# A change to a kernel

A Trainium2 kernel in raw Bass. Each change is traced through the code before it is run; then its result is given, and at the end why.

## The inputs

From the reference program:

~~~python
D_MODEL = 1024
BATCH = 1
SEQ = 2048
DEPTH = 1
CONV_WIDTH = 1024
CONV_KERNEL = 31
N_HEADS = 8
QK_NOPE_DIM = 128
QK_ROPE_DIM = 64
V_DIM = 128
Q_LORA_RANK = 256
KV_LORA_RANK = 256
ATTN_WIDTH = N_HEADS * V_DIM
ROPE_THETA = 10000.0
Q_BLOCK = 128
EPS = 1e-6
IN_SIZES = (
    CONV_WIDTH,
    CONV_WIDTH,
    CONV_WIDTH,
    Q_LORA_RANK,
    KV_LORA_RANK,
    QK_ROPE_DIM,
    ATTN_WIDTH,
    D_MODEL,
    D_MODEL,
)
IN_COLS = 3 * CONV_WIDTH + Q_LORA_RANK + KV_LORA_RANK + QK_ROPE_DIM + ATTN_WIDTH + 2 * D_MODEL
kernel_name = 'hybrid_conformer_mla_block'
_drawn_inputs = setup_inputs
def setup_inputs(seed: int = 0) -> dict:
    key = jax.random.key(seed)
    ks = jax.random.split(key, 24)
    f32 = jnp.float32
    def nrm(k, shape, fan_in, mult=1.0):
        return jax.random.normal(k, shape, f32) * (mult * fan_in ** -0.5)
    def gain(k, shape):
        return 1.0 + 0.02 * jax.random.normal(k, shape, f32)
    x = jax.random.normal(ks[0], (BATCH, SEQ, D_MODEL), f32)
    c = jax.random.normal(ks[1], (BATCH, D_MODEL), f32)
    offsets = jax.random.randint(ks[2], (BATCH, 1), 0, 2048, jnp.int32)
    positions = (offsets + jnp.arange(SEQ, dtype=jnp.int32)[None, :]).astype(jnp.int32)
    return {
        'x': x,
        'c': c,
        'positions': positions,
        'w_ada': nrm(ks[3], (DEPTH, D_MODEL, 3 * D_MODEL), D_MODEL, 0.5),
        'b_ada': 0.02 * jax.random.normal(ks[4], (DEPTH, 3 * D_MODEL), f32),
        'norm_w': gain(ks[5], (DEPTH, D_MODEL)),
        'w_in': nrm(ks[6], (DEPTH, D_MODEL, IN_COLS), D_MODEL),
        'conv_w': nrm(ks[7], (DEPTH, CONV_KERNEL, CONV_WIDTH), CONV_KERNEL),
        'conv_b': 0.02 * jax.random.normal(ks[8], (DEPTH, CONV_WIDTH), f32),
        'conv_ln_w': gain(ks[9], (DEPTH, CONV_WIDTH)),
        'conv_ln_b': 0.02 * jax.random.normal(ks[10], (DEPTH, CONV_WIDTH), f32),
        'w_conv_out': nrm(ks[11], (DEPTH, CONV_WIDTH, D_MODEL), CONV_WIDTH),
        'q_norm_w': gain(ks[12], (DEPTH, Q_LORA_RANK)),
        'w_uq': nrm(ks[13], (DEPTH, Q_LORA_RANK, N_HEADS * (QK_NOPE_DIM + QK_ROPE_DIM)), Q_LORA_RANK),
        'kv_norm_w': gain(ks[14], (DEPTH, KV_LORA_RANK)),
        'w_ukv': nrm(ks[15], (DEPTH, KV_LORA_RANK, N_HEADS * (QK_NOPE_DIM + V_DIM)), KV_LORA_RANK),
        'w_attn_out': nrm(ks[16], (DEPTH, ATTN_WIDTH, D_MODEL), ATTN_WIDTH),
        'w_out': nrm(ks[17], (DEPTH, D_MODEL, D_MODEL), D_MODEL),
        'final_norm_w': gain(ks[18], (D_MODEL,)),
    }
def setup_inputs(seed=0):
    import zlib
    import numpy as np
    out = dict(_drawn_inputs(seed))
    spreads = {}
    factors = {'b_ada': 8.0,
     'norm_w': 8.0,
     'conv_b': 28.959,
     'conv_ln_w': 39.264,
     'conv_ln_b': 39.882,
     'q_norm_w': 8.0,
     'w_uq': 5.661,
     'kv_norm_w': 8.0,
     'final_norm_w': 8.573}
    for name, (base, spread) in spreads.items():
        noise = np.random.default_rng([zlib.crc32(name.encode()), seed]).standard_normal(out[name].shape)
        drawn = base * np.exp(spread * noise) if base else spread * noise
        out[name] = __import__('jax').numpy.asarray(drawn.astype(out[name].dtype))
    for name, factor in factors.items():
        out[name] = (out[name] * factor).astype(out[name].dtype)
    return out
~~~

## The kernel

This version passes the check below. Parts that the changes do not touch are left out, as marked.

~~~python
from contextlib import ExitStack
import concourse.bass as bass
from concourse import mybir
ALU = mybir.AluOpType
ACT = mybir.ActivationFunctionType
AX = mybir.AxisListType
F32 = mybir.dt.float32
F32R = mybir.dt.float32r
BF16 = mybir.dt.bfloat16
I32 = mybir.dt.int32
P = 128
D = 1024
KT = D // P
S = 2048
TC = 512
NC_ = S // TC
TAPS = 31
H = 8
NOPE, ROPE, VD = 128, 64, 128
LAT = 256
LT = LAT // P
CONVW = 1024
C_VAL, C_GLU, C_AGATE = 0, CONVW, 2 * CONVW
C_CQ = 3 * CONVW
C_CKV = C_CQ + LAT
C_KPE = C_CKV + LAT
C_BGATE = C_KPE + ROPE
C_GA = C_BGATE + D
C_GB = C_GA + D
QH = NOPE + ROPE
KVH = NOPE + VD
EPS = 1e-6
NEG = -1e30
R_C, R_NORM, R_BADA, R_CONVB, R_LNW, R_LNB, R_QN, R_KVN, R_END = 0, 8, 16, 40, 48, 56, 64, 66, 68
def split3(pe, out, wh, wl, xh, xl, first, last):
    pe.matmul(out, wh, xh, start=first, stop=False)
    pe.matmul(out, wh, xl, start=False, stop=False)
    return pe.matmul(out, wl, xh, start=False, stop=last)
class Kernel:
    def __init__(self, nc, ctx, ins, out):
        self.nc, self.out = nc, out
        self.x, self.c, self.positions, self.freqs = ins["x"], ins["c"], ins["positions"], ins["freqs"]
        self.w_ada, self.b_ada, self.norm_w, self.w_in = ins["w_ada"], ins["b_ada"], ins["norm_w"], ins["w_in"]
        self.conv_w, self.conv_b = ins["conv_w"], ins["conv_b"]
        self.conv_ln_w, self.conv_ln_b = ins["conv_ln_w"], ins["conv_ln_b"]
        self.q_norm_w, self.kv_norm_w, self.w_uq, self.w_ukv = (
            ins["q_norm_w"], ins["kv_norm_w"], ins["w_uq"], ins["w_ukv"])
        self.w_conv_out, self.w_attn_out, self.w_out = ins["w_conv_out"], ins["w_attn_out"], ins["w_out"]
        self.final_norm_w = ins["final_norm_w"]
        dram = lambda n, s, d: nc.dram_tensor(n, s, d).ap()
        self.gate_dram = dram("gate_dram", [P, D], F32)
        self.ckv_dram = dram("ckv_dram", [2, P, LT, S], F32)
        self.kr_dram = dram("kr_dram", [2, ROPE, S], F32)
        self.trig_dram = dram("trig_dram", [P, S], F32)
        self.agate_dram = dram("agate_dram", [D, S], F32)
        self.bgate_dram = dram("bgate_dram", [D, S], F32)
        self.ga_dram = dram("ga_dram", [D, S], F32)
        self.gb_dram = dram("gb_dram", [D, S], F32)
        self.conv_dram = dram("conv_dram", [D, S], F32)
        self.qlat_dram = dram("qlat_dram", [NC_, P, 2, LT, TC], F32)
        self.v_dram = dram("v_dram", [H * P, S // P, VD], F32)
        self.attn_dram = dram("attn_dram", [D, S], F32)
        self.yb_dram = dram("yb_dram", [D, S], F32)
        self.merged_dram = dram("merged_dram", [D, S], F32)
        sb = lambda n, s, d: ctx.enter_context(nc.sbuf_tensor(n, s, d))
        self.ident = sb("ident", [P, P], F32)
        self.ident16 = sb("ident16", [P, P], BF16)
        self.mask = sb("mask", [P, P], BF16)
        self.mean_mat = sb("mean_mat", [P, P], F32)
        self.eps = sb("eps", [P, 1], F32)
        self.prm_t = sb("prm_t", [P, R_END], F32)
        self.taps_t = sb("taps_t", [P, KT * TAPS], F32)
        self.cact = sb("cact", [P, KT], F32)
        self.gate_col = sb("gate_col", [P, KT], F32)
# ... lines 75 to 81 stand in the diff
    with ExitStack() as ctx:
        sb = lambda n, s, d: ctx.enter_context(nc.sbuf_tensor(n, s, d))
        sem = lambda n: ctx.enter_context(nc.semaphore(n))
        prm = sb("prm", [R_END, P], F32)
        taps = sb("taps", [TAPS, D], F32)
        wada = [sb(f"wada{i}", [P, KT, WCOLS], F32) for i in range(W_SLOTS)]
        xs = [sb(f"xs{i}", [P, D], F32) for i in range(X_SLOTS)]
        sq = sb("sq", [P, D], BF16)
        ss = sb("ss", [P, TT], F32)
        full = [sb(f"full{i}", [P, TC], F32) for i in range(FULLS)]
        shift = sb("shift", [P, KT], F32)
        gain = sb("gain", [P, KT], F32)
        ps_par = ctx.enter_context(nc.psum_tensor("ps_par", [P, 512], F32))
        ps_ada = ctx.enter_context(nc.psum_tensor("ps_ada", [P, 2 * KT], F32))
        ps_x = ctx.enter_context(nc.psum_tensor("ps_x", [P, BANKS, TC], F32))
        row = wada[0][0:1].rearrange("p t n -> p (t n)")
# ... lines 98 to 103 stand in the diff
        x_in = [sem(f"x_in{g}") for g in range(NC_)]
        first_in = sem("first_in")
        consts = sem("consts")
        params_t = sem("params_t")
        params_sb = sem("params_sb")
        cact_done = sem("cact_done")
        ada_mm = sem("ada_mm")
        row_done = sem("row_done")
        ada_turned = sem("ada_turned")
        ada_vec = sem("ada_vec")
        sums_done = sem("sums_done")
        root_done = sem("root_done")
        rstd_done = sem("rstd_done")
        x_scaled = sem("x_scaled")
        x_turned = sem("x_turned")
        full_done = sem("full_done")
        hi_done = sem("hi_done")
        lo_done = sem("lo_done")
        rows = [(R_C, KT, k.c), (R_NORM, KT, k.norm_w), (R_BADA, 3 * KT, k.b_ada), (R_CONVB, KT, k.conv_b),
                (R_LNW, KT, k.conv_ln_w), (R_LNB, KT, k.conv_ln_b), (R_QN, LT, k.q_norm_w), (R_KVN, LT, k.kv_norm_w)]
        w_ada = k.w_ada.rearrange("o (t p) n -> p (o t) n", p=P)
        w_in = k.w_in.rearrange("o (t p) n -> p (o t) n", p=P)
        x_rows = k.x.rearrange("o (i p) d -> (o i) p d", p=P)
        with nc.Block() as block:
            @block.sync
            def _(sp):
                def ada(n):
                    if n >= W_SLOTS:
                        sp.wait_ge(ada_mm, n - W_SLOTS + 1)
                    sp.dma_start(wada[n % W_SLOTS][:], w_ada[:, :, n * WCOLS:(n + 1) * WCOLS]).then_inc(
                        wada_in[n % W_SLOTS], 16)
                def load_x(i):
                    if i >= REUSED:
                        sp.wait_ge(x_turned, KT * ((i - REUSED) // QB + 1))
                    elif i >= OWN:
                        sp.wait_ge(ada_mm, PIECES - W_SLOTS + 2 + (i - OWN) // 2)
                    sp.dma_start(x_at[i], x_rows[i]).then_inc(x_in[i // QB], 16)
                for r, n, src in rows:
                    sp.dma_start(prm[r:r + n, :], src.rearrange("o (t p) -> (o t) p", p=P)).then_inc(params_in, 16)
                sp.dma_start(taps[:], k.conv_w.rearrange("o t c -> (o t) c")).then_inc(params_in, 16)
                for n in range(W_SLOTS):
# ... lines 145 to 154 stand in the diff
                    load_x(i)
                sp.wait_ge(first_in, 32)
            @block.gpsimd
            def _(pool):
                pool.memset(k.ident[:], 0.0).then_inc(consts, 1)
                pool.memset(k.mask[:], 0.0).then_inc(consts, 1)
                pool.memset(k.mean_mat[:], 1.0 / D).then_inc(consts, 1)
                pool.memset(k.eps[:], EPS).then_inc(consts, 1)
                pool.wait_ge(consts, 4)
                pool.affine_select(out=k.ident[:], in_=k.ident[:], compare_op=ALU.not_equal, fill=1.0, base=0,
                                   pattern=[[-1, P]], channel_multiplier=1).then_inc(consts, 1)
                pool.affine_select(out=k.mask[:], in_=k.mask[:], compare_op=ALU.is_ge, fill=NEG, base=0,
                                   pattern=[[-1, P]], channel_multiplier=1).then_inc(consts, 1)
                pool.wait_ge(consts, 6)
                pool.tensor_copy(k.ident16[:], k.ident[:]).then_inc(consts, 1)
                for i in range(TT):
                    pool.wait_ge(rstd_done, i // QB + 1)
                    pool.tensor_scalar(x_at[i], x_at[i], ss[:, i:i + 1], 1.0,
                                       ALU.mult, ALU.mult).then_inc(x_scaled, 1)
            @block.scalar
            def _(act):
                act.wait_ge(params_sb, 1)
                act.activation(k.cact[:], k.prm_t[:, R_C:R_C + KT], ACT.Silu).then_inc(cact_done, 1)
                def roots(g):
                    act.wait_ge(x_in[g], 16 * QB)
                    for i in range(g * QB, (g + 1) * QB):
                        if i:
                            act.wait_ge(sums_done, i)
                        act.activation(sq[:], x_at[i], ACT.Square,
                                       accum_out=ss[:, i:i + 1]).then_inc(sums_done, 1)
                    s = ss[:, g * QB:(g + 1) * QB]
                    act.wait_ge(sums_done, (g + 1) * QB)
# ... lines 187 to 196 stand in the diff
                        n = g * KT + t
                        act.wait_ge(x_turned, n + 1)
                        if n >= FULLS:
# ... lines 200 to 207 stand in the diff
                dve.tensor_copy(k.prm_t[:], ps_par[:, 0:R_END]).then_inc(params_sb, 1)
                dve.tensor_copy(k.taps_t[:], ps_par[:, P:P + KT * TAPS]).then_inc(params_sb, 1)
                def invert(g):
                    s = ss[:, g * QB:(g + 1) * QB]
# ... lines 212 to 217 stand in the diff
                dve.tensor_tensor(gain[:], ps_ada[:, KT:2 * KT], k.prm_t[:, R_BADA + KT:R_BADA + 2 * KT],
# ... lines 219 to 225 stand in the diff
                    for t in range(KT):
                        n = g * KT + t
                        hi, lo = (a[:, t, g * TC:(g + 1) * TC] for a in (k.h_hi, k.h_lo))
                        dve.wait_ge(full_done, n + 1)
# ... lines 230 to 237 stand in the diff
                pe.wait_ge(params_in, 16 * (len(rows) + 1))
                pe.transpose(ps_par[:, 0:R_END], prm[:], k.ident[0:R_END, 0:R_END]).then_inc(params_t, 1)
                for t in range(KT):
                    mm = pe.transpose(ps_par[:, P + t * TAPS:P + (t + 1) * TAPS], taps[:, t * P:(t + 1) * P],
                                      k.ident[0:TAPS, 0:TAPS])
                mm.then_inc(params_t, 1)
                pe.wait_ge(cact_done, 1)
                for n in range(PIECES):
                    pe.wait_ge(wada_in[n % W_SLOTS], 16 * (n // W_SLOTS + 1))
                    for t in range(KT):
                        mm = pe.matmul(ps_x[0:1, n * WCOLS // TC, n * WCOLS % TC:n * WCOLS % TC + WCOLS], k.cact[:, t:t + 1],
                                       wada[n % W_SLOTS][:, t, :], start=(t == 0), stop=(t == KT - 1))
                    mm.then_inc(ada_mm, 1)
                for j in range(2 * KT):
                    if j % QB == 0:
                        pe.wait_ge(row_done, j // QB + 1)
                    mm = pe.transpose(ps_ada[:, j:j + 1], row[:, j * P:(j + 1) * P], k.ident[0:1, 0:1])
                    if j % KT == KT - 1:
                        mm.then_inc(ada_turned, 1)
                for g in range(NC_):
                    pe.wait_ge(x_scaled, QB * (g + 1))
                    for t in range(KT):
                        n = g * KT + t
                        if n >= BANKS:
                            pe.wait_ge(full_done, n - BANKS + 1)
                        for j in range(QB):
                            mm = pe.transpose(ps_x[:, n % BANKS, j * P:(j + 1) * P],
                                              x_at[g * QB + j][:, t * P:(t + 1) * P], k.ident[:])
                        mm.then_inc(x_turned, 1)
def ada_columns(pe, out, w, cact):
    for m in range(w.shape[2] // P):
        for t in range(KT):
            mm = pe.matmul(out[:, m:m + 1], w[:, t, m * P:(m + 1) * P], cact[:, t:t + 1],
                           start=(t == 0), stop=(t == KT - 1))
    return mm
def projection_phase(k):
    nc = k.nc
    PRE = 5
    PER = 6
    KINDS = ["glu", "val", "ga", "gb", "agate", "bgate"]
    COLS = {"glu": C_GLU, "val": C_VAL, "ga": C_GA, "gb": C_GB, "agate": C_AGATE, "bgate": C_BGATE}
    OUTS = {"ga": k.ga_dram, "gb": k.gb_dram, "agate": k.agate_dram, "bgate": k.bgate_dram}
    FUNC = {"glu": ACT.Sigmoid, "val": ACT.Copy, "ga": ACT.Sigmoid, "gb": ACT.Sigmoid,
            "agate": ACT.Silu, "bgate": ACT.Silu}
    PAD = TAPS - 1
    TWO_PI = 6.283185307179586
    C1 = 6.28125
    C2 = float(round((TWO_PI - C1) * 2.0 ** 20) / 2.0 ** 20)
    C3 = TWO_PI - C1 - C2
    MAGIC = 1.5 * 2.0 ** 23
    PI_BELOW = 3.1415925
    NORM = (R_QN, R_KVN)
    GCOLS = 128
    LAT_TILES = 2 * LT
    N_ANGLE = 9
    KPE_HALF = 2 * TC
    with ExitStack() as ctx:
        sb = lambda n, s, d: ctx.enter_context(nc.sbuf_tensor(n, s, d))
        sem = lambda n: ctx.enter_context(nc.semaphore(n))
        raw = k.raw
        wada = sb("wada_gate", [P, KT, GCOLS], F32)
        w_hi = [sb(f"w_hi{i}", [P, KT, P], F32R) for i in range(2)]
        w_lo = [sb(f"w_lo{i}", [P, KT, P], F32R) for i in range(2)]
        u = sb("u", [P, PAD + S], F32)
        acc = sb("acc", [P, S], F32)
        sg = sb("sg", [P, S], F32)
        lat = sb("lat", [P, LT, S], F32)
        stage = lat[:, LT - 1, :].rearrange("p (c n) -> p c n", c=NC_)
        part_hi = sb("part_hi", [P, LT, TC], F32R)
        part_lo = sb("part_lo", [P, LT, TC], F32R)
        freqs = sb("freqs", [P, 2], F32)
        halfpi = sb("halfpi", [P, 1], F32)
        ang, turns = u[:, PAD:], sg[:]
        kpe = lat[:, LT - 1, :]
        sq = acc[:].rearrange("p (i t n) -> p i t n", i=2, t=LT)
        ps = ctx.enter_context(nc.psum_tensor("ps_proj", [P, 2 * NC_, TC], F32))
        raw_in = [sem(f"raw_in{i}") for i in range(2)]
        hi_made = sem("w_hi_made")
        lo_made = sem("w_lo_made")
        chunk_mm = sem("chunk_mm")
# ... lines 318 to 334 left out
        part_hi_done, part_lo_done = sem("part_hi_done"), sem("part_lo_done")
# ... lines 336 to 353 left out
        with nc.Block() as block:
            @block.sync
            def _(sp):
# ... lines 357 to 361 left out
                def store_tile(dst, q_chunks):
                    sp.wait_ge(chunk_out, q_chunks + NC_)
                    sp.dma_start(dst, lat[:, LT - 1, :]).then_inc(stored, 16)
                for t in range(PRE):
# ... lines 366 to 374 left out
                    if t in (LT, 2 * LT):
                        for c in range(NC_):
                            n = (t // LT - 1) * NC_ + c
                            sp.wait_ge(part_lo_done, n + 1)
                            dst = (k.qlat_dram[c].rearrange("p h t n -> h p t n") if t == LT else
                                   k.ckv_dram[:, :, :, c * TC:(c + 1) * TC])
                            sp.dma_start(dst[0], part_hi[:].bitcast(F32)).then_inc(part_out, 16)
                            sp.dma_start(dst[1], part_lo[:].bitcast(F32)).then_inc(part_out, 16)
                for c in range(2):
                    sp.wait_ge(part_lo_done, 2 * NC_ + c + 1)
                    for h, part in enumerate((part_hi, part_lo)):
# ... lines 386 to 405 left out
            def _(act):
# ... lines 407 to 410 left out
                    act.activation(w_hi[slot][:], raw[slot][:], ACT.Copy).then_inc(hi_made, 1)
                split_hi(0, 0, 16, None)
                split_hi(1, 1, 16, None)
                pre_need = [16, 16, 32, 32, 80]
                act.wait_ge(filled, 1)
                act.wait_ge(angle_step, N_ANGLE)
                act.activation(ang[0:ROPE, :], ang[0:ROPE, :], ACT.Sin, bias=halfpi[0:ROPE, :]).then_inc(trig_done, 1)
                act.activation(ang[ROPE:P, :], ang[ROPE:P, :], ACT.Sin, scale=freqs[ROPE:P, 1:2]).then_inc(trig_done, 1)
                def square(n):
                    c = n % NC_
                    if n >= 2:
                        act.wait_ge(scaled, n - 1)
                    act.activation(sq[:, n % 2], lat[:, :, c * TC:(c + 1) * TC], ACT.Square).then_inc(squared, 1)
                for t in range(PRE):
                    for c in range(NC_):
                        x = lat[:, :, c * TC:(c + 1) * TC]
                        if t in (LT, 2 * LT):
                            n = (t // LT - 1) * NC_ + c
                            act.wait_ge(mean_mm, n + 1)
                            act.activation(sq[:, n % 2, 1, :], ps[:, NC_ + c, :], ACT.Sqrt, scale=D / LAT,
                                           bias=k.eps[:]).then_inc(rooted, 1)
                            act.wait_ge(scaled, n + 1)
                            if n:
                                act.wait_ge(part_out, 32 * n)
                            act.activation(part_hi[:], x, ACT.Copy).then_inc(part_hi_done, 1)
                            if c + 2 < NC_:
                                square(n + 2)
                        act.wait_ge(chunk_mm, t * NC_ + c + 1)
                        if t >= LT:
                            act.wait_ge(part_lo_done, ((t - LT) // LT) * NC_ + c + 1)
                        if t < LAT_TILES:
                            dst = lat[:, t % LT, c * TC:(c + 1) * TC]
                        else:
                            dst = stage[:, c, :]
                        act.activation(dst, ps[:, t % 2 * NC_ + c, :], ACT.Copy).then_inc(chunk_out, 1)
                        if t in (LT - 1, 2 * LT - 1) and c < 2:
                            act.wait_ge(chunk_out, t * NC_ + c + 1)
                            square(t // LT * NC_ + c)
                    n = t + 2
                    need = pre_need[n] if n < PRE else raw_count(0, n - PRE)
                    split_hi(n, n % 2, need, (t + 1) * NC_)
                for c in range(2):
                    act.wait_ge(kpe_step, 3)
                    act.wait_ge(part_out, 32 * (2 * NC_ + c))
                    act.activation(part_hi[0:ROPE].rearrange("p t n -> p (t n)"),
                                   kpe[0:ROPE, c * KPE_HALF:(c + 1) * KPE_HALF], ACT.Copy).then_inc(part_hi_done, 1)
                with act.Fori(0, H) as i:
                    n_stored = 0
                    for q, kind in enumerate(KINDS):
                        bank = (PRE + q) % 2 * NC_
                        for c in range(NC_):
                            act.wait_ge(chunk_mm, i * (PER * NC_) + ((PRE + q) * NC_ + c + 1))
                            if kind == "glu":
                                dst = sg[:, c * TC:(c + 1) * TC]
                                if c == 0:
                                    act.wait_ge(glu_used, i + 1)
                            elif kind == "val":
                                dst = u[:, PAD + c * TC:PAD + (c + 1) * TC]
                                if c == 0:
                                    act.wait_ge(conv_done, i + 1)
                            else:
                                dst = stage[:, c, :]
                                if c == 0:
                                    act.wait_ge(stored, i * (16 * len(OUTS)) + 16 * (1 + n_stored))
                            act.activation(dst, ps[:, bank + c, :], FUNC[kind]).then_inc(chunk_out, 1)
                        n_stored += kind in OUTS
                        j = i if q + 2 < PER else i + 1
                        split_hi(0, (PRE + q) % 2, raw_count(j, (q + 2) % PER),
                                 i * (PER * NC_) + (PRE + q + 1) * NC_)
            @block.gpsimd
            def _(pool):
                pool.memset(halfpi[:], TWO_PI / 4).then_inc(filled, 1)
                pool.memset(u[:, 0:PAD], 0.0).then_inc(filled, 1)
                pool.wait_ge(filled, 2)
                pool.sem_inc(glu_used, 1)
                def split_lo(n_made, slot):
                    pool.wait_ge(hi_made, n_made)
                    pool.tensor_tensor(w_lo[slot][:], raw[slot][:], w_hi[slot][:].bitcast(F32),
                                       ALU.subtract).then_inc(lo_made, 1)
                def gate_piece(n):
# ... lines 491 to 502 stand in the diff
                    for q, kind in enumerate(KINDS):
                        if kind == "ga":
                            pool.wait_ge(chunk_out, i * (PER * NC_) + (PRE + 2) * NC_)
                            pool.tensor_tensor(u[:, PAD:], u[:, PAD:], sg[:], ALU.mult).then_inc(glu_used, 1)
                        split_lo(i * PER + (PRE + q + 3), (PRE + q) % 2)
            @block.vector
            def _(dve):
                dve.wait_ge(pos_in, 32)
                cs = ang[0:ROPE, :]
                for n, angle in enumerate([
                        lambda: dve.tensor_copy(ang, kpe.bitcast(I32)),
                        lambda: dve.tensor_scalar(ang, ang, freqs[:, 0:1], None, ALU.mult),
                        lambda: dve.tensor_scalar(turns, ang, 1.0 / TWO_PI, MAGIC, ALU.mult, ALU.add),
                        lambda: dve.tensor_scalar(turns, turns, MAGIC, None, ALU.subtract),
                        lambda: dve.scalar_tensor_tensor(ang, turns, -C1, ang, ALU.mult, ALU.add),
                        lambda: dve.scalar_tensor_tensor(ang, turns, -C2, ang, ALU.mult, ALU.add),
                        lambda: dve.scalar_tensor_tensor(ang, turns, -C3, ang, ALU.mult, ALU.add),
                        lambda: dve.tensor_scalar(ang, ang, PI_BELOW, -PI_BELOW, ALU.min, ALU.max),
                        lambda: dve.scalar_tensor_tensor(cs, cs, -1.0, cs, ALU.mult, ALU.min)]):
                    if n:
                        dve.wait_ge(angle_step, n)
                    angle().then_inc(angle_step, 1)
                def sum_squares(n):
                    dve.wait_ge(squared, n + 1)
                    dve.tensor_tensor(sq[:, n % 2, 0, :], sq[:, n % 2, 0, :], sq[:, n % 2, 1, :],
                                      ALU.add).then_inc(summed, 1)
                def normalise(n):
                    a, c = divmod(n, NC_)
                    root = sq[:, n % 2, 1, :]
                    x = lat[:, :, c * TC:(c + 1) * TC]
                    dve.wait_ge(rooted, n + 1)
                    dve.reciprocal(root, root).then_inc(inverted, 1)
                    dve.wait_ge(inverted, n + 1)
                    for t in range(LT):
# ... lines 537 to 544 stand in the diff
                    dve.tensor_tensor(k.gate_col[:, c], ps[:, gate_bank(n), 0:GCOLS // P],
                                      k.prm_t[:, R_BADA + 2 * KT + c.start:R_BADA + 2 * KT + c.stop],
                                      ALU.add).then_inc(gate_read, 1)
                for a in range(2):
                    sum_squares(a * NC_)
                    gate_column(4 * a)
                    sum_squares(a * NC_ + 1)
                    gate_column(4 * a + 1)
                    for c in range(NC_):
                        normalise(a * NC_ + c)
                        if c + 2 < NC_:
                            sum_squares(a * NC_ + c + 2)
                        if c % 2:
                            gate_column(4 * a + 2 + c // 2)
                dve.wait_ge(trig_done, 2)
                dve.wait_ge(chunk_out, PRE * NC_)
                dve.tensor_tensor(turns[0:ROPE, :], kpe[ROPE:P, :], ang[ROPE:P, :], ALU.mult).then_inc(kpe_step, 1)
                dve.tensor_tensor(kpe[0:ROPE, :], kpe[0:ROPE, :], ang[0:ROPE, :], ALU.mult).then_inc(kpe_step, 1)
                dve.wait_ge(kpe_step, 2)
                dve.tensor_tensor(kpe[0:ROPE, :], kpe[0:ROPE, :], turns[0:ROPE, :], ALU.add).then_inc(kpe_step, 1)
                for c in range(2):
                    dve.wait_ge(part_hi_done, 2 * NC_ + c + 1)
                    dve.tensor_tensor(part_lo[0:ROPE].rearrange("p t n -> p (t n)"),
                                      kpe[0:ROPE, c * KPE_HALF:(c + 1) * KPE_HALF],
                                      part_hi[0:ROPE].rearrange("p t n -> p (t n)").bitcast(F32),
                                      ALU.subtract).then_inc(part_lo_done, 1)
                dve.sem_inc(conv_done, 1)
                dve.sem_inc(conv_out, 16)
                with dve.Fori(0, H) as i:
                    dve.wait_ge(glu_used, i + 2)
                    dve.wait_ge(conv_out, i * 16 + 16)
                    tap = lambda n: k.taps_t[:, bass.ds(i * TAPS + n, 1)]
                    dve.tensor_scalar(acc[:], u[:, 0:S], tap(0), k.prm_t[:, bass.ds(i + R_CONVB, 1)],
                                      ALU.mult, ALU.add).then_inc(conv_tap, 1)
                    for n in range(1, TAPS):
                        dve.wait_ge(conv_tap, i * (TAPS - 1) + n)
                        ins = dve.scalar_tensor_tensor(acc[:], u[:, n:n + S], tap(n), acc[:],
                                                       ALU.mult, ALU.add)
                        ins.then_inc(conv_tap if n < TAPS - 1 else conv_done, 1)
            @block.tensor
            def _(pe):
                def tile(slot, lo_need, free_need, means=None, roots=None, gate=None):
                    pe.wait_ge(lo_made, lo_need)
                    for c in range(NC_):
                        if gate is not None and c % 2:
                            n = 2 * gate + c // 2
                            pe.wait_ge(wada_in, 16 * (n + 1))
                            pe.wait_ge(chunk_out, (gate + 1) * NC_)
                            if means is not None:
                                pe.wait_ge(rooted, means + c // 2 + 1)
                            ada_columns(pe, ps[:, gate_bank(n), 0:GCOLS // P], wada, k.cact).then_inc(gate_mm, 1)
                        if means is not None:
                            pe.wait_ge(summed, means + c + 1)
                            pe.matmul(ps[:, NC_ + c, :], k.mean_mat[:], sq[:, (means + c) % 2, 0, :],
                                      start=True, stop=True).then_inc(mean_mm, 1)
                        if roots is not None:
                            pe.wait_ge(rooted, roots + c + 1)
                        if gate and c < 2:
                            pe.wait_ge(gate_read, 2 * (gate - 1) + c + 1)
                        if free_need is not None:
                            pe.wait_ge(chunk_out, free_need + c + 1)
                        out = ps[:, slot * NC_ + c, :]
                        for t in range(KT):
                            mm = split3(pe, out, w_hi[slot][:, t, :], w_lo[slot][:, t, :],
                                        k.h_hi[:, t, c * TC:(c + 1) * TC], k.h_lo[:, t, c * TC:(c + 1) * TC],
                                        t == 0, t == KT - 1)
                        mm.then_inc(chunk_mm, 1)
                for t in range(PRE):
                    tile(t % 2, t + 1, (t - 2) * NC_ if t >= 2 else None,
                         (t // LT - 1) * NC_ if t in (LT, 2 * LT) else None, 0 if t == LT + 1 else None,
                         t - 1 if t else None)
                pe.wait_ge(rooted, 2 * NC_)
                pe.wait_ge(gate_read, D // GCOLS)
                with pe.Fori(0, H) as i:
                    for q in range(PER):
                        tile((PRE + q) % 2, i * PER + (PRE + q + 1), i * (PER * NC_) + (PRE + q - 2) * NC_)
def value_phase(k):
    nc = k.nc
    V_BANKS = 8
    SLOTS = 3
# ... lines 625 to 628 left out
    with ExitStack() as ctx:
# ... lines 630 to 656 left out
        with nc.Block() as block:
# ... lines 658 to 728 left out
            def _(dve):
# ... lines 730 to 736 left out
                for half in range(HALVES):
                    dve.wait_ge(w_hi_made, half + 1)
                    dve.tensor_tensor(w_lo[half][:], raw[half][:], w_hi[half][:].bitcast(F32),
                                      ALU.subtract).then_inc(w_lo_made, 1)
                copy_half(dve, lambda to, src: dve.tensor_copy(to, src), 1)
                dve.wait_ge(head_hi_made, 1)
                dve.tensor_tensor(k.wl[:], k.head_raw[:], k.wh[:].bitcast(F32), ALU.subtract)
# ... lines 744 to 751 left out
def attention_phase(k):
# ... lines 753 to 833 left out
    with ExitStack() as ctx:
# ... lines 835 to 909 left out
        with nc.Block() as block:
# ... lines 911 to 1118 left out
            def _(dve):
                dve.sem_inc(t_lo, LO_CREDIT)
                dve.sem_inc(o_done, O_CREDIT)
                def run(ev, at, prol=False):
                    number = order_of(ev)
                    for kind, n in ev:
                        if kind in ("QN", "K"):
# ... lines 1126 to 1131 left out
                            if kind == "QN":
                                ins = dve.scalar_tensor_tensor(qn_lo[:, s], bank, SCALE, qn_hi[:, s].bitcast(F32),
                                                               ALU.mult, ALU.subtract)
                            else:
                                ins = dve.tensor_tensor(kn_lo[:, s], bank, kn_hi[:, s].bitcast(F32), ALU.subtract)
# ... lines 1137 to 1151 left out
                        elif kind == "RL":
                            s = slice(n * TC, (n + 1) * TC)
                            dve.wait_ge(rope_hi, n + 1 if prol else at.i * NC_ + (NC_ + n + 1))
                            dve.tensor_tensor(qr[ROPE:P, s], ra[n % 2][:], qr[0:ROPE, s].bitcast(F32),
                                              ALU.subtract).then_inc(rope_done, 1)
# ... lines 1157 to 1181 left out
                        elif kind == "T":
# ... lines 1183 to 1185 left out
                            dve.tensor_tensor(pt_lo[n % SLOTS][:, s], ps_t[:, n % 2, s],
                                              pt_hi[n % SLOTS][:, s].bitcast(F32), ALU.subtract).then_inc(t_lo, 1)
# ... lines 1188 to 1199 left out
            def _(pool):
# ... lines 1201 to 1204 left out
                def run(ev, at, prol=False):
                    for kind, n in ev:
                        if kind == "W":
                            pool.wait_ge(w_hi_made, at.i + 2)
                            pool.tensor_tensor(wl[:], raw[:], wh[:].bitcast(F32), ALU.subtract).then_inc(w_lo_made, 1)
                        elif kind == "VS":
# ... lines 1211 to 1213 left out
                            pool.tensor_tensor(v_lo[:, v, :], v_raw[n % 2][:], v_hi[:, v, :].bitcast(F32),
                                               ALU.subtract).then_inc(v_lo_made, 1)
# ... lines 1216 to 1228 left out
def output_phase(k):
    nc = k.nc
    N = NC_
    BANKS = 6
# ... lines 1233 to 1247 left out
    with ExitStack() as ctx:
# ... lines 1249 to 1262 left out
        ps = ctx.enter_context(nc.psum_tensor("o_ps", [P, BANKS, TC], F32))
# ... lines 1264 to 1305 left out
        with nc.Block() as block:
# ... lines 1307 to 1397 left out
            def _(pe):
# ... lines 1399 to 1404 left out
                for u in range(U_END):
# ... lines 1406 to 1408 left out
                    if u >= BANKS:
                        pe.wait_ge(bank_read, u - BANKS + 1)
                    for t in range(KT):
                        if m == 0:
                            pe.wait_ge(lo_done, n * KT + t + 1)
                        mm = split3(pe, ps[:, u % BANKS, :], w_hi[:, t, cols(m)], w_lo[:, t, cols(m)],
# ... lines 1415 to 1418 left out
                for f, (i, half) in enumerate(FINAL):
# ... lines 1420 to 1424 left out
                    pe.wait_ge(bank_read, u - BANKS + 1)
                    for t in range(KT):
                        if i % PER == 0 and half == 0:
                            pe.wait_ge(lo_done, n * KT + t + 1)
                        mm = split3(pe, ps[:, u % BANKS, :], a_hi[n % 2][:, t, q], a_lo[n % 2][:, t, q],
# ... lines 1430 to 1488 left out
            def _(pool):
                def weight_lo(w, m):
                    pool.wait_ge(hi_made, w * KT + m + 1)
                    pool.tensor_tensor(w_lo[:, :, cols(m)], raw[m % 2][:], w_hi[:, :, cols(m)].bitcast(F32),
                                       ALU.subtract).then_inc(lo_made, 1)
# ... lines 1494 to 1518 left out
            def _(dve):
# ... lines 1520 to 1526 left out
                def operand_lo(c, ts):
                    src = z if is_conv(c) else v
                    for t in ts:
                        dve.wait_ge(hi_done, c * KT + t + 1)
                        dve.tensor_tensor(a_lo[c % 2][:, t, :], src[:, t, :], a_hi[c % 2][:, t, :].bitcast(F32),
                                          ALU.subtract).then_inc(lo_done, 1)
                def conv_step(c, step):
# ... lines 1534 to 1538 left out
                    elif step == "centre":
                        dve.wait_ge(mean_mm, 2 * j + 1)
                        for h in range(2):
                            t = slice(h * HALF, (h + 1) * HALF)
                            dve.tensor_tensor(v[:, t, :], v[:, t, :], wide(ps_m[:, 0, :]),
                                              ALU.subtract).then_inc(centred, 1)
# ... lines 1545 to 1557 left out
                for u in range(U_END):
# ... lines 1559 to 1567 left out
                    dve.tensor_tensor(y[u % SL][:], ps[:, u % BANKS, :], g[u % SL][:], ALU.mult).then_inc(bank_read, 1)
# ... lines 1569 to 1577 left out
                for f, (i, half) in enumerate(FINAL):
# ... lines 1579 to 1583 left out
                    dve.tensor_tensor(res[i % XS][:, s], ps[:, u % BANKS, :], gate_row[:, s],
# ... lines 1585 to 1643 left out
~~~

## The check

Each version is built for the chip and then run in the instruction-level simulator with its race detector on. The run must end, and the outputs must be finite and agree with the reference within bounds. A version can fail by a data race, a semaphore race, a deadlock, NaN or inf, wrong values, a read of memory that it has not written, or a refusal by the build. The simulator fills memory that was never written with NaN and refuses most reads of bytes that still belong to an earlier tile.

## Change 1, to the kernel above

~~~diff
--- before.py
+++ after.py
@@ -75,7 +75,7 @@
 def setup_phase(k):
     nc = k.nc
     WCOLS = 256
-    W_SLOTS, X_SLOTS, BANKS, FULLS = 4, 6, 6, 2
+    W_SLOTS, X_SLOTS, BANKS, FULLS = 3, 8, 6, 2
     PIECES = 2 * D // WCOLS
     QB = TC // P
     TT = S // P
@@ -98,6 +98,7 @@
         halves = [w[:, h * KT // 2:(h + 1) * KT // 2, :].rearrange("p t n -> p (t n)") for w in wada[1:] for h in range(2)]
         x_at = [x[:] for x in xs] + halves
         x_at += x_at[:TT - len(x_at)]
+        ROOTS_AT = {(0, 5): 2, (1, 3): 3}
         OWN, REUSED = X_SLOTS, X_SLOTS + len(halves)
         params_in = sem("params_in")
         wada_in = [sem(f"wada_in{i}") for i in range(W_SLOTS)]
@@ -145,10 +146,12 @@
                     ada(n)
                 for i in range(QB):
                     load_x(i)
-                for n in range(W_SLOTS, PIECES):
+                for n in range(W_SLOTS, 2 * W_SLOTS):
                     ada(n)
                 for i in range(QB, X_SLOTS):
                     load_x(i)
+                for n in range(2 * W_SLOTS, PIECES):
+                    ada(n)
                 for i in range(2):
                     sp.dma_start(k.raw[i][:], w_in[:, :, C_CQ + i * P:C_CQ + (i + 1) * P]).then_inc(first_in, 16)
                 for i in range(X_SLOTS, TT):
@@ -187,10 +190,10 @@
                     act.activation(s, s, ACT.Sqrt, scale=1.0 / D, bias=k.eps[:]).then_inc(root_done, 1)
                 act.wait_ge(consts, 4)
                 roots(0)
+                roots(1)
                 for b in range(2 * D // TC):
                     act.wait_ge(ada_mm, max((b + 1) * TC // WCOLS, PIECES - W_SLOTS + 1))
                     act.activation(row[:, b * TC:(b + 1) * TC], ps_x[0:1, b, :], ACT.Copy).then_inc(row_done, 1)
-                roots(1)
                 act.wait_ge(ada_vec, 4)
                 for g in range(NC_):
                     for t in range(KT):
@@ -200,8 +203,8 @@
                             act.wait_ge(lo_done, n - FULLS + 1)
                         act.activation(full[n % FULLS][:], ps_x[:, n % BANKS, :], ACT.Identity,
                                        scale=gain[:, t:t + 1], bias=shift[:, t:t + 1]).then_inc(full_done, 1)
-                        if t == 3 and 1 <= g + 1 < NC_ - 1:
-                            roots(g + 2)
+                        if (g, t) in ROOTS_AT:
+                            roots(ROOTS_AT[g, t])
             @block.vector
             def _(dve):
                 dve.wait_ge(params_t, 2)
@@ -212,6 +215,7 @@
                     dve.wait_ge(root_done, g + 1)
                     dve.reciprocal(s, s).then_inc(rstd_done, 1)
                 invert(0)
+                invert(1)
                 dve.wait_ge(ada_turned, 2)
                 dve.tensor_tensor(shift[:], ps_ada[:, 0:KT], k.prm_t[:, R_BADA:R_BADA + KT],
                                   ALU.add).then_inc(ada_vec, 1)
@@ -219,7 +223,6 @@
                                   ALU.add).then_inc(ada_vec, 1)
                 dve.wait_ge(ada_vec, 2)
                 dve.tensor_scalar_add(gain[:], gain[:], 1.0).then_inc(ada_vec, 1)
-                invert(1)
                 dve.wait_ge(ada_vec, 3)
                 dve.tensor_tensor(gain[:], gain[:], k.prm_t[:, R_NORM:R_NORM + KT], ALU.mult).then_inc(ada_vec, 1)
                 for g in range(NC_):
@@ -230,8 +233,8 @@
                         dve.tensor_copy(hi, full[n % FULLS][:]).then_inc(hi_done, 1)
                         dve.wait_ge(hi_done, n + 1)
                         dve.tensor_tensor(lo, full[n % FULLS][:], hi.bitcast(F32), ALU.subtract).then_inc(lo_done, 1)
-                        if t == 5 and g + 2 < NC_:
-                            invert(g + 2)
+                        if (g, t) in ROOTS_AT:
+                            invert(ROOTS_AT[g, t])
             @block.tensor
             def _(pe):
                 pe.wait_ge(consts, 6)
@@ -491,12 +494,20 @@
                     if n:
                         pool.wait_ge(gate_mm, n)
                     pool.dma_start(wada[:], w_ada[:, :, 2 * D + n * GCOLS:2 * D + (n + 1) * GCOLS]).then_inc(wada_in, 16)
+                def part_lo_of(a, c):
+                    pool.wait_ge(part_hi_done, a * NC_ + c + 1)
+                    pool.tensor_tensor(part_lo[:], lat[:, :, c * TC:(c + 1) * TC], part_hi[:].bitcast(F32),
+                                       ALU.subtract).then_inc(part_lo_done, 1)
                 split_lo(1, 0)
                 split_lo(2, 1)
                 gate_piece(0)
                 for t in range(PRE):
                     split_lo(t + 3, t % 2)
-                    for n in (2 * t + 1, 2 * t + 2):
+                    for h in range(2):
+                        if t + 1 in (LT, 2 * LT):
+                            for c in ((0,), (1, 2, 3))[h]:
+                                part_lo_of((t + 1) // LT - 1, c)
+                        n = 2 * t + 1 + h
                         if n < D // GCOLS:
                             gate_piece(n)
                 with pool.Fori(0, H) as i:
@@ -537,8 +548,6 @@
                         ins = dve.scalar_tensor_tensor(x[:, t, :], x[:, t, :], k.prm_t[:, NORM[a] + t:NORM[a] + t + 1],
                                                        root, ALU.mult, ALU.mult)
                     ins.then_inc(scaled, 1)
-                    dve.wait_ge(part_hi_done, n + 1)
-                    dve.tensor_tensor(part_lo[:], x, part_hi[:].bitcast(F32), ALU.subtract).then_inc(part_lo_done, 1)
                 def gate_column(n):
                     c = slice(n * (GCOLS // P), (n + 1) * (GCOLS // P))
                     dve.wait_ge(gate_mm, n + 1)
~~~

### Trace

1. The diff, in order.
- `W_SLOTS, X_SLOTS` go from 4, 6 to 3, 8: `wada`, `xs`, `halves`, `x_at`, `OWN`, `REUSED`, and every wait built on `W_SLOTS`.
- `ROOTS_AT = {(0, 5): 2, (1, 3): 3}` is new.
- SP order becomes ada 3..5, x 4..7, ada 6..7.
- ACT: `roots(1)` moves before the row copies, and later roots follow `ROOTS_AT`.
- DVE: `invert(1)` moves up, and later inverts follow `ROOTS_AT`.
- Projection: the subtraction into `part_lo` moves from DVE to Pool as `part_lo_of`, and `normalise` loses its `part_hi_done` wait.

2. Sizes. A `wada` slot is 8 x 256 x 4 = 8 KiB per partition and an `xs` slot is 4 KiB. Before: 32 + 24 = 56 KiB. After: 24 + 32 = 56 KiB. Space is unchanged. `halves` has 4 entries, `x_at` has 8 + 4 = 12 and then 4 repeats, so 16 = TT. `OWN` = 8 and `REUSED` = 12.

3. Which pieces use which slot? `PIECES` = 2048 / 256 = 8. With `n % 3`, slot 0 takes 0, 3, 6; slot 1 takes 1, 4, 7; slot 2 takes 2, 5. Before, `n % 4` ended the slots at pieces 4, 5, 6, 7 in slot order. The last users are now pieces 6, 7 and 5.

4. Weight reload. `sp.wait_ge(ada_mm, n - W_SLOTS + 1)`: piece 3 waits for 1, piece 6 for 4, piece 7 for 5. Piece 6 replaces piece 3, which is done at count 4. PE waits `16 * (n // W_SLOTS + 1)`: piece 6 needs 48 on slot 0 and piece 7 needs 48 on slot 1. These are consistent, and each slot's loads are serialised by the matmul counts, so these waits are sound.

5. The row. `row = wada[0][0:1]` covers all 2048 values of partition 0 of slot 0. ACT writes it after `act.wait_ge(ada_mm, max((b + 1) * TC // WCOLS, PIECES - W_SLOTS + 1))`. The second term is now 8 - 3 + 1 = 6. For b = 0, 1, 2, 3 the waits are 6, 6, 6, 8. Is slot 0 free at 6? Count 6 means pieces 0..5 are done. Piece 6 lives in slot 0 and finishes at count 7. Before, the term was 5, exactly one past piece 4, the last user.

6. Does another edge order ACT behind piece 6? Ahead of the row copies ACT waits on `params_sb`, `x_in[0]`, `sums_done`, `consts`, and now `x_in[1]` through `roots(1)`. SP issues x 4..7 before ada(6), so `x_in[1]` says nothing of ada(6), and none of these semaphores follows piece 6's matmuls. ada(6) needs only `ada_mm` 4, so its DMA may still be landing, and PE's piece 6 reads `wada[0][:, t, :]` for every t. ACT's copies for b = 0..2 overwrite partition 0, columns 0..1535, of the same buffer. This is an unordered write against a DMA write and against matmul reads.

7. The x tiles in `halves`. `x_at[8]` and `x_at[9]` are the halves of `wada[1]`; `x_at[10]` and `x_at[11]` those of `wada[2]`. The wait is `PIECES - W_SLOTS + 2 + (i - OWN) // 2`: for i = 8, 9 it is 7; for i = 10, 11 it is 8. `wada[1]`'s last user is piece 7, finished only at count 8. So x 8 may be loaded while piece 7 is being read, or while its own DMA is landing. Both DMAs issue from SP, but the Trainium skill's page on DMA says that two DMAs through one queue are not ordered without a completion wait. The intervening `raw` loads add no wait either. This is a second race. For i = 10, 11 count 8 covers piece 5, so slot 2 is safe.

8. Before this change the same formula gave 6 for i = 6, 7 on `wada[1]`, whose last piece was 5. The formula assumed that 8 divides evenly by the slot count, and 3 breaks it.

9. Could a hang come first? SP reaches x 4..7 after `ada_mm` 3. PE's pieces need `cact_done`, which ACT raises before roots. `roots(1)` needs only x 4..7. Pieces 6 and 7 need counts 4 and 5. DVE's `invert(1)` needs `root_done` 2, which ACT now makes early. `roots(2)` at (0, 5) needs x 8..11, gated by `ada_mm` up to 8. `roots(3)` at (1, 3) needs x 12..15, gated by `x_turned` 8. PE's n = 6, 7 need `full_done` 1, 2. No cycle here. DVE inverts 2 and 3 at the same positions as ACT, after `full_done` for that n.

10. Reuse of x slots: x 12 lands on `x_at[0]` after `x_turned` >= 8, so group 0's transposes have finished; Pool's scaling and the squares precede those through `x_scaled` and `rstd_done`. That part is ordered.

11. Pool's `part_lo_of`. It waits `part_hi_done` >= a*4 + c + 1. ACT raised that after `scaled` n+1 and `part_out` 32n, so `lat` is normalised and the previous `part_lo` store has landed. ACT overwrites `lat` only after `part_lo_done`. The operands are SBUF F32, which GpSimd may access.

12. Can the gate pieces block Pool? At t = 1, h = 0: `part_lo_of(0, 0)`, then `gate_piece(3)` needs `gate_mm` 3, made by PE in tile 2 at c = 1, which needs `rooted` 1. `rooted` 1 precedes `part_hi_done` 1. At h = 1, c = 1, 2, 3 come before `gate_piece(4)`, which needs `gate_mm` 4; PE makes it at tile 2, c = 3, after piece 3 is loaded and `rooted` 2. That closes. t = 3 repeats it with a = 1, pieces 7 and none.

13. The wait removed from DVE. The next `sum_squares(n + 2)` has its own `squared` wait, and ACT squares after `part_hi`. The final `part_lo` writes by DVE wait for `part_hi_done` 9 and 10, behind ACT's `part_out` 256 and 288. The 256 needs all eight Pool results stored, so `part_lo_done` increments stay ordered.

14. Weighing. The projection move holds up on the printed lines. The setup phase has two unordered overlaps: ACT's `row` against piece 6 in `wada[0]`, and the load of x 8, 9 against piece 7 in `wada[1]`. Neither depends on a hidden line. The row write is met first. Wrong values might follow on some timing, but the missing order exists on every schedule, so the race detector is expected to stop on a data race in setup.

Verdict before the run: it fails with a data race (chance of passing: 3 in 100).

### Result

The version failed with a data race.

~~~text
RaceCondition: Single-core race (core 0)
WRITE(wada0) without proper synchronization with prior op READ(wada0) which is PE instruction #58, but this WRITE is only synchronized with PE instructions through #57.
Prior Instruction I-516 :  PE Matmult wait:S[wada_in0]>=48 out=[dt.float32@ps_x_set+1536:[[3072, 1], [1, 256]]] in=[dt.float32@wada0_set:[[2048, 128], [1, 256]], dt.float32@cact_set:[[8, 128], [1, 1]]] start_tensor_calc=True stop_tensor_calc=False tile_size=(128, 32) tile_position=(0, 0) 
Current Instruction I-175 : ACT Activation wait:S[ada_mm]>=6 out=[dt.float32@wada0_set:[[2048, 1], [1, 512]]] in=[dt.float32@ps_x_set:[[3072, 1], [1, 512]], 0, 1, 0] func=ActivationFunctionType.Copy  update:S[row_done]++1
~~~

## Trying a fix

Steps 5 and 6 found it: ACT I-175 writes `wada0` behind `ada_mm`>=6, while PE I-516, `wada_in0`>=48, reads piece 6 there. The row needs count 7. Step 7's same slip under x 8 and 9 needs count 8.

~~~diff
--- before.py
+++ after.py
@@ -138,5 +138,5 @@
                         sp.wait_ge(x_turned, KT * ((i - REUSED) // QB + 1))
                     elif i >= OWN:
-                        sp.wait_ge(ada_mm, PIECES - W_SLOTS + 2 + (i - OWN) // 2)
+                        sp.wait_ge(ada_mm, PIECES)
                     sp.dma_start(x_at[i], x_rows[i]).then_inc(x_in[i // QB], 16)
                 for r, n, src in rows:
@@ -193,5 +193,5 @@
                 roots(1)
                 for b in range(2 * D // TC):
-                    act.wait_ge(ada_mm, max((b + 1) * TC // WCOLS, PIECES - W_SLOTS + 1))
+                    act.wait_ge(ada_mm, max((b + 1) * TC // WCOLS, (PIECES - 1) // W_SLOTS * W_SLOTS + 1))
                     act.activation(row[:, b * TC:(b + 1) * TC], ps_x[0:1, b, :], ACT.Copy).then_inc(row_done, 1)
                 act.wait_ge(ada_vec, 4)
~~~

The row waits become 7, 7, 7, 8, so piece 6 has finished in slot 0. Tiles 8 to 11 wait for all eight pieces, which covers both other slots. Neither wait can close a cycle, since pieces 6 and 7 need only counts 4 and 5 and their loads precede both waits in SP order. Space is unchanged. The remaining risk is a fault in the moved `part_lo` subtraction or in left-out lines, though the printed waits order both. Chance of passing: 90 in 100.

The patched version passed the check.

The pass confirms that both new waits suffice under the race detector; no run tested the `PIECES` hunk alone, and the patched version was not run on a chip. The patch cures the fault. It gives up the overlap of the first three row copies with piece 6, and of the load of tiles 8 and 9 with piece 7. The forecast's "both waits in SP order" is false: the row wait is ACT's.

## Why change 1 failed

The deciding rule comes from the code and the message: a write must be ordered after every earlier read of those bytes. For a slot reused behind `ada_mm`, that means waiting for at least the index of its last piece plus one. With 4 slots, `wada[0]` ended at piece 4 and `row` waited for 5, which protected these lines before the change.

A chip would be exposed too. The Trainium skill's architecture page says that engines run in parallel, ordered only by semaphores, and calls unsynced access a real hazard. ACT could overwrite piece 6's weights in partition 0 before PE reads them, or piece 6's DMA could overwrite `row`. Not run.

The trace in hindsight. The verdict was right. Steps 3, 5 and 6 decided it, and they hold. Step 7's second fault was never reported, because the check stopped at the first; it follows from the printed counts, and the patched version mends it as well. That version's pass settles, for the simulator, the doubts over hangs in steps 9 and 12 and over the moved subtraction in steps 11 and 13. Step 13 rests partly on left-out lines. Step 11 calls the operands F32, but its output `part_lo` is declared F32R; this does not touch the ordering.

To carry over. When a change alters the number of slots in a ring whose buffers are reused afterwards, recompute which slot each of the last pieces occupies and compare it with the count that every reuse waits for. A formula such as `PIECES - W_SLOTS + 1` matches slot 0 only if the piece count is a multiple of the slot count.
